# A change to a kernel

A Trainium2 kernel in raw Bass. Each change is traced through the code before it is run; then its result is given, and at the end why.

## The inputs

From the reference program:

~~~python
D_MODEL = 1024
BATCH = 1
SEQ = 256
DEPTH = 2
CHUNK = 64
Q_BLOCK = 128
P_DIM = 256
MLA_HEADS = 8
MLA_NOPE = 64
MLA_ROPE = 32
MLA_V = 64
Q_LORA = 256
KV_LORA = 256
ROPE_BASE = 10000.0
SB_HEADS = 8
SB_DIM = 64
FOX_HEADS = 16
FOX_DIM = 64
D_FF = ((-(-8 * D_MODEL // 3)) + 255) // 256 * 256
DEEPNORM_ALPHA = (2.0 * DEPTH) ** 0.25
DEEPNORM_BETA = (8.0 * DEPTH) ** -0.25
N_EVEN = (DEPTH + 1) // 2
N_ODD = DEPTH // 2
IN_A = Q_LORA + KV_LORA + MLA_ROPE
IN_B = 3 * SB_HEADS * SB_DIM
IN_C = 3 * FOX_HEADS * FOX_DIM + FOX_HEADS
MIX_A = MLA_HEADS * MLA_V + SB_HEADS * SB_DIM
MIX_C = FOX_HEADS * FOX_DIM
DEPTH_2 = 1
D_MIX = D_MODEL
RET_HEADS = 4
RET_DK = 128
RET_DV = 128
RET_CHUNK = 128
NSA_HEADS = 8
NSA_KV_GROUPS = 2
NSA_HPG = NSA_HEADS // NSA_KV_GROUPS
NSA_DH = 64
CMP_LEN = 32
CMP_STRIDE = 16
CMP_HID = 256
SEL_BLOCK = 64
SEL_TOPN = 16
WINDOW = 512
FORCED_SCORE = 1e9
ROPE_THETA = 10000.0
PEER_HEADS = 8
PEER_NKEYS = 128
PEER_TOPK = 16
PEER_DQ = 256
def setup_inputs(seed=0):
    out = dict(first_inputs(seed))
    for name, value in second_inputs(seed + 1).items():
        if name != "x":
            out[name + "_2"] = value
    return out
def setup_inputs(seed=0):
    import zlib
    import numpy as np
    out = dict(_drawn_inputs(seed))
    spreads = {}
    factors = {'a_q_norm': 8.0,
     'a_kv_norm': 8.0,
     'ple_b_gate': 8.0,
     'b_ada_2': 3.448,
     'g_norm_mix_2': 8.0,
     'pe_cmp_k_2': 8.0,
     'pe_cmp_v_2': 8.0,
     'w_cmp_k1_2': 3.569,
     'b_cmp_k1_2': 8.0,
     'w_cmp_k2_2': 3.546,
     'b_cmp_v1_2': 40.966,
     'g_norm_ffn_2': 7.647,
     'g_norm_final_2': 7.789}
    for name, (base, spread) in spreads.items():
        noise = np.random.default_rng([zlib.crc32(name.encode()), seed]).standard_normal(out[name].shape)
        drawn = base * np.exp(spread * noise) if base else spread * noise
        out[name] = __import__('jax').numpy.asarray(drawn.astype(out[name].dtype))
    for name, factor in factors.items():
        out[name] = (out[name] * factor).astype(out[name].dtype)
    return out
~~~

## The kernel

This version passes the check below. Parts that the changes do not touch are left out, as marked.

~~~python
from contextlib import ExitStack
import numpy as np
import concourse.bass as bass
from concourse import mybir
F32 = mybir.dt.float32
F32R = mybir.dt.float32r
U32 = mybir.dt.uint32
ALU = mybir.AluOpType
ACT = mybir.ActivationFunctionType
AX = mybir.AxisListType
ENG = mybir.EngineType
P = 128
S = 256
NT = S // P
D = 1024
KD = D // P
HALF = 512
# ... lines 18 to 20 left out
NH = 8
DH = 64
FOXH = 16
CHUNK = 64
NOPE, ROPE = 64, 32
QKD = NOPE + ROPE
# ... lines 27 to 31 left out
TOPK = 16
FIRST = 36
TB = 4
# ... lines 35 to 61 left out
class Lane:
    def __init__(self, nc, engine, name):
        self.e, self.sem, self.n, self.seen = engine, nc.alloc_semaphore(f"{name}_done"), 0, {}
    def did(self, instruction):
        instruction.then_inc(self.sem, 1)
        self.n += 1
        return (self.sem, self.n)
    def wait(self, *results):
        for r in results:
            if r is None:
                continue
            sem, value = r
            if self.seen.get(id(sem), 0) < value:
                self.e.wait_ge(sem, value)
                self.seen[id(sem)] = value
def build(nc, a, out):
# ... lines 78 to 80 left out
    T, C, V, G = pe.e, act.e, dve.e, pool.e
    lanes = (pe, act, dve, pool)
    base = ExitStack()
    def barrier(who=lanes):
        for lane in who:
            lane.wait(*[(o.sem, o.n) for o in lanes if o.n], used_to_now())
    def release():
        barrier((act, dve, pool))
    def sb(stack, name, shape, dt=F32):
        return stack.enter_context(nc.sbuf_tensor(name, shape, dt))
    def load(engine, dst, src, name):
        sem = nc.alloc_semaphore(f"ld_{name}")
        engine.dma_start(dst, src).then_inc(sem, 16)
        return (sem, 16)
    banks = base.enter_context(nc.psum_tensor("bank", [P, 8 * HALF], F32))
    bank = [banks[:, i * HALF:(i + 1) * HALF] for i in range(8)]
# ... lines 97 to 119 left out
        src = stream[bass.ds(q, 1)].rearrange("a p n -> (a p) n")
# ... lines 121 to 124 left out
    def split_high(q, i=None):
        s, rounds = (0, 0) if i is None else (i * BODY, i * (BODY // RING))
# ... lines 127 to 131 left out
    def split_low(q, i=None, low=V):
        s = 0 if i is None else i * BODY
# ... lines 134 to 144 left out
    def step(products, low=V, hold=False, meantime=None):
# ... lines 146 to 148 left out
        if hold and held["from"] is None:
            held["from"] = q
        if held["from"] is None:
# ... lines 152 to 154 left out
        if held["from"] is None:
            split_low(q + AHEAD, low=low)
            ada_step()
# ... lines 158 to 162 left out
    def held_over():
        n = len(held_pieces())
        held["from"] = None
        for _ in range(n):
            ada_step()
# ... lines 168 to 171 left out
    operand = {"ready": []}
    def need_x(k):
        if operand["ready"]:
            pe.wait(operand["ready"][k // 2])
    first_token = {}
    def two_k(dst, j, nk, left, need, hold=False, by_token=False, meantime=None):
        def products(h, l):
# ... lines 179 to 181 left out
            for a_, b_ in ((0, 0), (0, 1), (1, 0), (1, 1)):
                t, kk = (a_, b_) if by_token else (b_, a_)
                k, ts, cs = ks[kk], slice(t * P, (t + 1) * P), slice(kk * HALF, (kk + 1) * HALF)
                last = mm3(dst[t], (left[0][:, k, ts], left[1][:, k, ts]), (h[:, cs], l[:, cs]), k == 0, k == nk - 1)
                if by_token and t == 0 and kk == 1:
                    first_token["done"] = pe.did(last)
# ... lines 188 to 191 left out
    def project(left, nk, dst, width=HALF, need=no_need, hold=False, by_token=False):
        if width == HALF:
            for j in range(nk // 2):
                done = two_k(dst, j, nk, left, need_x if left[0] is xh else need, hold and 2 * j + 2 == nk,
                             by_token and 2 * j + 2 == nk)
            return done
        def products(h, l):
            for k in range(nk):
                for t in range(NT):
                    ts = slice(t * P, (t + 1) * P)
                    last = mm3(dst[t], (left[0][:, k, ts], left[1][:, k, ts]),
# ... lines 203 to 205 left out
    def feature_piece(dst, low=V):
        def products(h, l):
            for k in range(KD):
                need_x(k)
                last = mm3(dst, (h[:, k * P:(k + 1) * P], l[:, k * P:(k + 1) * P]),
# ... lines 211 to 213 left out
    ada = {"next": None, "turn": 0, "every": 2}
    def ada_step():
        ada["turn"] += 1
        if ada["every"] and ada["turn"] % ada["every"] == 0:
            ada_now()
    def ada_now():
        n = ada["next"]
        if n is None or n > 6 * KD:
            return
        if n < 6 * KD:
            act.wait(ada["done"][n - 2] if n >= 2 else None)
            C.dma_start(ada["tile"][n % 2][:, :], a["w_ada"][n]).then_inc(ada["sem"][n % 2], 16)
        if n >= 1:
            m = n - 1
            t = ada["tile"][m % 2]
            dve.wait((ada["sem"][m % 2], 16 * (m // 2 + 1)), ada["cond"])
            ada["done"].append(dve.did(V.tensor_tensor_reduce(
                out=t[:, :], in0=t[:, :], in1=ada["silu_c"][:, :], scale=1.0, scalar=0.0,
                op0=ALU.mult, op1=ALU.add, accum_out=mod[:, m:m + 1])))
        ada["next"] = n + 1
# ... lines 234 to 246 left out
    def split_banks(banks, turned, gain, bias, tmp, lows):
        operand["ready"] = []
        highs = []
        for j in range(len(banks) + 1):
            if j < len(banks):
                k = 2 * j
                dve.wait(turned[j])
                g = dve.did(V.tensor_scalar(tmp[:, k, :], banks[j][:, 0:S], gain(k), bias(k), ALU.mult, ALU.add))
                act.wait(g)
                g = act.did(C.activation(tmp[:, k + 1, :], banks[j][:, S:2 * S], ACT.Identity, bias=bias(k + 1),
                                         scale=gain(k + 1)))
# ... lines 258 to 260 left out
            if j > 0:
# ... lines 262 to 264 left out
                operand["ready"].append(dve.did(V.tensor_tensor(xl[:, 2 * i:2 * i + 2, :], src, xh[:, 2 * i:2 * i + 2, :],
# ... lines 266 to 272 left out
    def rsqrt(dst, src, eps_added):
        pool.wait(eps_added)
        return pool.did(G.tensor_tensor(dst, src, nhalf[:, 0:src.shape[1]], ALU.pow))
# ... lines 276 to 292 left out
    def layer_norm(z, st, first, y, src, turn_banks, g, b, lows, meanwhile=None):
# ... lines 294 to 301 left out
        n0 = act.did(C.activation(z[:, 0, :], z[:, 0, :], ACT.Identity, bias=ln_nbias[:, 0:1], scale=ln_rstd[:, 0:1]))
# ... lines 303 to 315 left out
        sv0, src = rms["sv0"], ss[:, :, 0]
# ... lines 317 to 330 left out
    def x_block(t, g, r):
        gs = slice(g * HALF, (g + 1) * HALF)
        m = dve.did(V.tensor_tensor(x[:, t, gs], z[:, t, gs], rows[:, r, gs], ALU.mult))
        V.wait_ge(*m)
        return dve.did(V.tensor_tensor(x[:, t, gs], x[:, t, gs], rows[:, r + 1, gs], ALU.add))
    def rope(dst, src, cos, sin, h, d, scope_tiles, ready, free=None):
# ... lines 337 to 343 left out
        dve.wait(*ready, free)
# ... lines 345 to 348 left out
        return pool.did(G.tensor_tensor(dst, tav, tbv, ALU.add)), m
# ... lines 350 to 359 left out
    def new_operand():
        operand["ready"] = [None] * (KD // 2)
    def deliver(j, b, done):
        src = b[:, :].rearrange("p (a t) -> p a t", a=2)
        act.wait(done)
        hi = act.did(C.activation(xh[:, 2 * j:2 * j + 2, :], src, ACT.Copy))
        dve.wait(hi)
        operand["ready"][j] = dve.did(V.tensor_tensor(xl[:, 2 * j:2 * j + 2, :], src, xh[:, 2 * j:2 * j + 2, :],
                                                      ALU.subtract))
    def softmax_stream(units, mask, scale, scores, turns, outs, taken, give, masked, fill, opened=None, closing=None):
# ... lines 370 to 378 left out
        for st in range(len(units) + 3):
            u = st
            if u < len(units):
                _, q, k, v, gate, _, _, ready = units[u]
                b = scores[u % 2]
                pe.wait(masked.get(u - 2), *ready())
                T.matmul(b[:, 0:P], q[:, 0:P], k[:, 0:P], start=True, stop=True, skip_group_check=True)
                scored = pe.did(T.matmul(b[:, P:3 * P], q[:, P:2 * P], k, start=True, stop=True,
                                         skip_group_check=True))
                dve.wait(scored, expd.get(u - 2))
                masked[u] = dve.did(V.scalar_tensor_tensor(sc[u % 2][:, :], b[:, 0:384], scale, mask,
                                                           ALU.mult, ALU.add))
                V.wait_ge(*masked[u])
                V.tensor_reduce(nm[:, u, 0:1], sc[u % 2][:, 0:P], AX.X, ALU.max, negate=True)
                mx = dve.did(V.tensor_reduce(nm[:, u, 1:2], sc[u % 2][:, P:384], AX.X, ALU.max, negate=True))
                act.wait(mx, turned.get(u - 3))
                C.activation(pr[u % 3][:, 0:P], sc[u % 2][:, 0:P], ACT.Exp, bias=nm[:, u, 0:1],
                             accum_out=sums[:, u, 0:1])
                expd[u] = act.did(C.activation(pr[u % 3][:, P:384], sc[u % 2][:, P:384], ACT.Exp,
                                               bias=nm[:, u, 1:2], accum_out=sums[:, u, 1:2]))
            u = st - 1
            if 0 <= u < len(units):
                gate = units[u][4]
                V.wait_ge(*expd[u])
                m = dve.did(V.tensor_scalar(rec[:, u, :], sums[:, u, :], TINY, None, ALU.max))
                V.wait_ge(*m)
                m = dve.did(V.reciprocal(rec[:, u, :], rec[:, u, :]))
                if gate is not None:
                    V.wait_ge(*m)
                    m = dve.did(V.tensor_tensor(rec[:, u, :], rec[:, u, :], gate, ALU.mult))
                pool.wait(m, expd[u])
                V.wait_ge(*m)
                normed[u] = [
                    dve.did(V.tensor_scalar(pr[u % 3][:, 0:P], pr[u % 3][:, 0:P], rec[:, u, 0:1], None, ALU.mult)),
                    pool.did(G.tensor_scalar(pr[u % 3][:, P:384], pr[u % 3][:, P:384], rec[:, u, 1:2], None, ALU.mult))]
            u = st - 2
            if 0 <= u < len(units):
                b = turns[u % 2]
                pe.wait(*normed[u], moved.get(u - 2))
                for c in range(3):
                    last = T.transpose(b[:, c * P:(c + 1) * P], pr[u % 3][:, c * P:(c + 1) * P], ident)
                turned[u] = pe.did(last)
                lane = dve if u % 2 else act
                lane.wait(turned[u], valued.get(u - 2))
                if u % 2:
                    moved[u] = dve.did(V.tensor_copy(pt[u % 2][:, :], b[:, 0:384]))
                else:
                    moved[u] = act.did(C.activation(pt[u % 2][:, :], b[:, 0:384], ACT.Copy))
            u = st - 3
            if 0 <= u < len(units):
                h, _, _, v, _, first, last_of_head, _ = units[u]
                b = outs[h // 4 % len(outs)]
                T.wait_ge(*moved[u])
                if h % 4 == 0 and first:
                    pe.wait(taken.get(h // 4 - len(outs)))
                    if opened:
                        opened(h // 4)
                valued[u] = pe.did(values_T(head_region(b, h), pt[u % 2], v, first and not opened, last_of_head))
                if h % 4 == 3 and last_of_head:
# ... lines 438 to 444 stand in the diff
            pe.wait(*ready, done.get(j - len(banks)))
            for kk in range(2):
                for t in range(NT):
                    s = src[2 * j + kk](t)
# ... lines 449 to 458 stand in the diff
    def cst(nm_, lo=0, n=None):
        b0, e0 = EARLY[nm_]
        return con[:, b0 + lo:(e0 if n is None else b0 + lo + n)]
    layers = ExitStack()
    rows = sb(layers, "rows", [P, 5, D])
    ada["tile"] = [sb(layers, f"ada{i}", [P, D]) for i in range(2)]
    ada["sem"] = [nc.alloc_semaphore(f"ada_landed{i}") for i in range(2)]
    ada["silu_c"] = sb(layers, "silu_c", [P, D])
    ada["done"] = []
    xt_f = sb(layers, "x_feature_major", [P, KD, S])
    z = sb(layers, "z", [P, NT, D])
    ln_mv = sb(layers, "ln_mv", [P, NT, 2])
    ln_var = sb(layers, "ln_var", [P, NT])
    ln_rstd = sb(layers, "ln_rstd", [P, NT])
    ln_nbias = sb(layers, "ln_nbias", [P, 1])
    def load_pair(j):
        return load(sp, xt_f[:, 2 * j:2 * j + 2, :], a["x_fm"][:, 2 * j:2 * j + 2, :], f"x_fm{j}")
    ld_xt = [load_pair(0)]
    load_piece(0, 0)
    ld_xt += [load_pair(j) for j in range(1, KD // 2)]
    for q in range(1, RING):
        load_piece(q, q)
    with sp.Fori(1, pieces // RING) as i:
        for u in range(RING):
            sp.wait_ge(s_low, RING * i + (u - RING + 1))
            load_piece(u, RING * i + u)
    for q in range(pieces - pieces % RING, pieces):
        sp.wait_ge(s_low, q - RING + 1)
        load_piece(q % RING, q)
    zero_set = dve.did(V.memset(z[:, 0, 0:S], 0.0))
    half_set = dve.did(V.memset(nhalf[:, :], -0.5))
    T.wait_ge(*zero_set)
    for _ in range(13):
        idle = T.matmul(bank[7][:, 0:S], z[:, 0, 0:P], z[:, 0, 0:S], start=True, stop=True, skip_group_check=True)
    idled = pe.did(idle)
    for j in range(KD // 2):
        js = slice(2 * j, 2 * j + 2)
        act.wait(ld_xt[j])
        hi = act.did(C.activation(xh[:, js, :], xt_f[:, js, :], ACT.Copy))
        dve.wait(hi)
        operand["ready"].append(dve.did(V.tensor_tensor(xl[:, js, :], xt_f[:, js, :], xh[:, js, :], ALU.subtract)))
        if j < AHEAD:
            split(j)
    ld_keep = load(C, keep[:, :], a["keep"], "keep")
    ld_vec = load(C, vec[:, :], a["vec"], "vec")
    def load_behind(used, dst, src, nm_):
        G.wait_ge(s_used, used)
        return load(G, dst, src, nm_)
    def load_tables(used, first, after):
        lo, hi = EARLY[first][0], EARLY[after][0] if after else EARLY["_size"]
        return load_behind(used, con[:, lo:hi], a["early"][:, lo:hi], f"tables_{first}")
    ld_rope = load_tables(1, "cos_a", "chunked")
    later = {"masks": load_tables(7, "chunked", "causal")}
    def mixer_a():
        scope = ExitStack()
        sbv = sb(scope, "sb_v", [P, NT, HALF])
        va = sb(scope, "va", [P, NT, HALF])
        qT = sb(scope, "qa_T", [P, NH, S])
        kT = sb(scope, "ka_T", [P, NH, S])
# ... lines 518 to 530 left out
        ka = sb(scope, "ka", [P, NT, NH, QKD])
# ... lines 532 to 535 left out
        moved, absd, ex = {}, {}, {}
        def sb_piece(kind, m, b, free):
# ... lines 538 to 540 left out
            dst, scale = (sqT, DH ** -0.5) if kind == "q" else (skT, 1.0)
            moved[kind, m] = act.did(C.activation(dst[:, m, :], bank[b][:, 0:S], ACT.Copy, scale=scale))
# ... lines 543 to 547 left out
        def sb_first(h, b, free):
# ... lines 549 to 551 left out
            absd[h] = act.did(C.activation(az[h % 2][:, :], bank[b][:, 0:384], ACT.Abs))
            C.wait_ge(*absd[h])
            ex[h] = act.did(C.activation(lz[:, h, :], az[h % 2][:, :], ACT.Exp, scale=-1.0))
        y = project((xh, xl), KD, bank[0:2])
        for lane in lanes:
            lane.wait(ld_keep, ld_rope, ld_vec, half_set)
# ... lines 558 to 582 left out
                    last = T.transpose(bank[3 + j][:, kk * S + t * P:kk * S + (t + 1) * P], cn[:, t, k * P:(k + 1) * P], ident)
            turned.append(pe.did(last))
        for k in range(4):
            dve.wait(turned[k // 2])
            g = dve.did(V.tensor_scalar(cT[:, k, :], bank[3 + k // 2][:, (k % 2) * S:(k % 2 + 1) * S],
                                        vcol("qkv_norm", k), None, ALU.mult))
        C.wait_ge(*g)
        hi = act.did(C.activation(ch[:, :, :], cT, ACT.Copy))
        V.wait_ge(*hi)
        c_in = dve.did(V.tensor_tensor(cl[:, :, :], cT, ch[:, :, :], ALU.subtract))
        pe.wait(krc)
        for t in range(NT):
            last = T.transpose(bank[2][:, S + t * ROPE:S + (t + 1) * ROPE], kr_f[:, t * P:(t + 1) * P], ident[0:ROPE, 0:ROPE])
        tk = pe.did(last)
        sb_piece("q", 1, 7, None)
        rd, kr_read = None, None
        for t in range(NT):
            rd, kr_read = rope(kr_t[:, t:t + 1, :],
                               bank[2][:, S + t * ROPE:S + (t + 1) * ROPE].rearrange("p (h d) -> p h d", h=1),
                               cst("cos_a", t * ROPE, ROPE), cst("sin_a", t * ROPE, ROPE), 1, ROPE, rt, [tk], rd)
        pool.wait(rd)
        for t in range(NT):
            kc = pool.did(G.tensor_copy(ka[:, t, :, NOPE:QKD], kr_t[:, t:t + 1, :].broadcast_to([P, NH, ROPE])))
        later["c"] = load_behind(8, ada["silu_c"][:, :], a["c"].broadcast_to([P, D]), "c")
        sb_piece("k", 1, 5, moved["q", 0])
        pe.wait(c_in)
        y = project((ch[:, 0:2, :], cl[:, 0:2, :]), 2, bank[0:2])
        act.wait(y, c_in)
        for t in range(NT):
            qn = act.did(C.activation(qa[:, t, :, 0:NOPE], bank[t][:, :].rearrange("p (h d) -> p h d", h=NH), ACT.Copy))
        pe.wait(moved["k", 0], kr_read)
        y = project((ch[:, 0:2, :], cl[:, 0:2, :]), 2, [bank[2][:, 0:256], bank[6][:, 0:256]], 256)
        for t, b in ((0, 2), (1, 6)):
            qr, q_read = rope(qa[:, t, :, NOPE:QKD], bank[b][:, 0:256].rearrange("p (h d) -> p h d", h=NH),
                              cst("cos_a", t * ROPE, ROPE), cst("sin_a", t * ROPE, ROPE), NH, ROPE, rt, [y], kc if t == 0 else qr)
        y = project((ch[:, 2:4, :], cl[:, 2:4, :]), 2, bank[3:5])
        C.wait_ge(*y)
        for t in range(NT):
            kn = act.did(C.activation(ka[:, t, :, 0:NOPE], bank[3 + t][:, :].rearrange("p (h d) -> p h d", h=NH), ACT.Copy))
        pe.wait(moved["q", 1], qn)
        y = project((ch[:, 2:4, :], cl[:, 2:4, :]), 2, [bank[7][:, :], bank[0][:, :]])
        C.wait_ge(*y)
        for t, b in ((0, 7), (1, 0)):
            vn = act.did(C.activation(va[:, t, :], bank[b][:, :], ACT.Copy))
        sb_first(0, 5, moved["k", 1])
        sb_piece("q", 2, 2, q_read)
        sb_first(1, 1, qn)
        sb_piece("k", 2, 6, q_read)
        sb_first(2, 5, ex[0])
        pe.wait(qr, qn)
        q1 = pair_turn(qT[:, 0:4, :], [lambda t, h=h: qa[:, t, h, :] for h in range(0, 4)], [vn], [bank[7], bank[0]])
        sb_piece("q", 3, 3, kn)
        sb_first(3, 1, ex[1])
        q2 = pair_turn(qT[:, 4:8, :], [lambda t, h=h: qa[:, t, h, :] for h in range(4, 8)], [q1], [bank[7], bank[0]])
        sb_piece("k", 3, 4, kn)
        sb_first(4, 5, ex[2])
        pe.wait(kc, kn)
        k1 = pair_turn(kT[:, 0:4, :], [lambda t, h=h: ka[:, t, h, :] for h in range(0, 4)], [q2], [bank[7], bank[0]])
        sb_first(5, 1, ex[3])
        pe.wait(moved["q", 2], moved["k", 2])
# ... lines 643 to 666 stand in the diff
        def give(j, b, done):
            deliver(j, b, done)
            return operand["ready"][j]
        def sb_softplus(h):
            V.wait_ge(*scored[h])
            dve.wait(ln)
            s1 = dve.did(V.scalar_tensor_tensor(lz[:, h, :], zb[h % 2][:, 0:384], 0.0, lz[:, h, :], ALU.max, ALU.add))
            V.wait_ge(*s1)
            spz[h] = dve.did(V.tensor_tensor(lz[:, h, :], lz[:, h, :], cst("past_neg"), ALU.mult))
        def sb_sums(h):
            b = zb[h % 2]
            T.wait_ge(*spz[h])
            T.matmul(b[:, 0:384], cst("suffix"), lz[:, h, :], start=False, stop=False, skip_group_check=True)
            cum[h] = pe.did(T.matmul(b[:, P:S], ones, lz[:, h, S:384], start=False, stop=True, skip_group_check=True))
        def sb_left(h):
            V.wait_ge(*cum[h])
            dve.wait(weighed.get(h - 2))
            left[h] = dve.did(V.scalar_tensor_tensor(az[h % 2][:, :], zb[h % 2][:, 0:384], 0.0, cst("past_add"),
                                                     ALU.min, ALU.add))
            C.wait_ge(*left[h])
            act.wait(valued.get(h - 2))
            weighed[h] = act.did(C.activation(wz[h % 2][:, :], az[h % 2][:, :], ACT.Exp))
        def sb_values(h):
            T.wait_ge(*weighed[h])
            if h % 4 == 0:
                pe.wait(operand["ready"][2 + h // 4 - 1] if h else sv_in)
            valued[h] = pe.did(values_T(head_region(bank[7], h), wz[h % 2],
                                        [sbv[:, s, h * DH:(h + 1) * DH] for s in range(2)]))
# ... lines 695 to 701 stand in the diff
            if 0 <= st - 1 < NH:
                sb_sums(st - 1)
            if 0 <= st - 2 < NH:
                sb_values(st - 2)
            if st < NH:
                sb_softplus(st)
            if 0 <= st - 1 < NH:
# ... lines 709 to 715 stand in the diff
        heads_scope.close()
    def mixer_c(st, norm):
        scope = ExitStack()
        qT = sb(scope, "foxq_T", [P, FOXH, S])
        kT = sb(scope, "foxk_T", [P, FOXH, S])
        vv = sb(scope, "fox_v", [P, NT, D])
        fz = sb(scope, "fox_f", [FOXH, S])
        fa = sb(scope, "fox_a", [FOXH, S])
        fe = sb(scope, "fox_e", [FOXH, S])
        fone = sb(scope, "fox_one", [FOXH, S])
        fcum = sb(scope, "fox_cum", [FOXH, S])
        qone = pool.did(G.memset(qT[DH:DH + 1, :, :], 1.0))
        copied = {}
        dve.wait(later["tables"])
        mh = sb(scope, "fox_mix_h", [P, KD, S], F32R)
        ml = sb(scope, "fox_mix_l", [P, KD, S], F32R)
        mixed, masked, split_mix, emptied = {}, {}, {}, {}
        QV = 256
        def give(j, b, done):
            src = b[:, :].rearrange("p (a t) -> p a t", a=2)
            C.wait_ge(*done)
            hi = act.did(C.activation(mh[:, 2 * j:2 * j + 2, :], src, ACT.Copy))
            V.wait_ge(*hi)
            return dve.did(V.tensor_tensor(ml[:, 2 * j:2 * j + 2, :], src, mh[:, 2 * j:2 * j + 2, :], ALU.subtract))
        def v_piece(c, half, b):
            def products(h, l):
                for kk in range(4):
                    k = 4 * half + kk
                    need_x(k)
                    for t in range(NT):
                        ts = slice(t * P, (t + 1) * P)
                        last = mm3(bank[b][:, t * QV:(t + 1) * QV], (xh[:, k, ts], xl[:, k, ts]),
                                   (h[:, kk * QV:(kk + 1) * QV], l[:, kk * QV:(kk + 1) * QV]), k == 0 and t == 0, k == KD - 1)
                return last
            if half == 0:
                pe.wait(emptied.get(b))
            y = step(products)
            if half == 1:
                C.wait_ge(*y)
                emptied[b] = act.did(C.activation(vv[:, :, c * QV:(c + 1) * QV],
                                                  bank[b][:, :].rearrange("p (t c) -> p t c", t=NT), ACT.Copy))
        def head_piece(kind, m, b):
            dst = qT if kind == "q" else kT
            pe.wait(emptied.get(b))
            y = feature_piece(bank[b][:, 0:S])
            C.wait_ge(*y)
            for odd in range(2):
                emptied[b] = copied[kind, 2 * m + odd] = act.did(
                    C.activation(dst[0:DH, 2 * m + odd, :], bank[b][odd * DH:(odd + 1) * DH, 0:S], ACT.Copy))
        def out_piece(g, j):
            b = bank[6:8] if g == 0 else bank[0:2]
            if j == 0 and g == 0:
                pe.wait(emptied[6], emptied[7])
            if j == 0 and g == 1:
                pe.wait(masked[FOXH - 2], masked[FOXH - 1])
            last = g == 1 and j == KD // 2 - 1
            mixed[g] = two_k(b, j, KD, (mh, ml), lambda k: pe.wait(split_mix[k // 2]), hold=j == KD // 2 - 1, by_token=last)
        V.memset(fone[:, :], 1.0)
        f = feature_piece(bank[4][:, 0:S])
# ... lines 775 to 779 left out
        ex = act.did(C.activation(fe[:, :], fa[:, :], ACT.Exp, scale=-1.0))
# ... lines 781 to 791 left out
        ld_cum = load(G, kT[DH:DH + 1, :, :], fcum[:, :], "fox_cum")
# ... lines 793 to 834 left out
        units = [(h, qT[0:DH + 1, h, :], kT[0:DH + 1, h, :], [vv[:, s, h * DH:(h + 1) * DH] for s in range(2)],
# ... lines 836 to 844 left out
        norm(first_token["done"], mixed[1], bank[0:2])
        for lane in (act, dve, pool):
            lane.wait(*before_norm)
        inner.close()
        scope.close()
    def ffn(st, scope, layer):
        hh = sb(scope, f"h_high{layer}", [P, KF, S], F32R)
        hl = sb(scope, f"h_low{layer}", [P, KF, S], F32R)
        sg = [sb(scope, f"silu{layer}_{i}", [P, S]) for i in range(3)]
        hf = [sb(scope, f"h_full{layer}_{i}", [P, S]) for i in range(3)]
        s_silu = nc.alloc_semaphore(f"silu_done{layer}")
        s_gate = nc.alloc_semaphore(f"gate_steps{layer}")
        q0 = pos["q"]
        def products_side_by_side():
            T.wait_ge(s_low, q0 + 2)
            for k in range(KD):
                need_x(k)
                for piece in range(2):
                    h, l = wh[(q0 + piece) % AHEAD], wl[(q0 + piece) % AHEAD]
                    last = mm3(bank[3 * piece][:, 0:S], (h[:, k * P:(k + 1) * P], l[:, k * P:(k + 1) * P]),
                               (xh[:, k, :], xl[:, k, :]), k == 0, k == KD - 1)
                    if k == KD - 1:
                        last.then_inc(s_used, 1)
        def tile(u, i):
            n3 = 0 if i is None else i * 3
            s = 0 if i is None else i * BODY
            q = q0 + 2 * u
            ga, gb = bank[u % 3], bank[3 + u % 3]
            for piece, g in ((0, ga), (1, gb)):
                if piece == 0:
                    if i is not None or u >= 3:
                        T.wait_ge(s_gate, 3 * n3 + 3 * (u - 3) + 1 if i is not None else 3 * (u - 3) + 1)
                def products(h, l, g=g):
                    for k in range(KD):
                        if i is None:
                            need_x(k)
                        last = mm3(g[:, 0:S], (h[:, k * P:(k + 1) * P], l[:, k * P:(k + 1) * P]),
                                   (xh[:, k, :], xl[:, k, :]), k == 0, k == KD - 1)
                    return last
                if u or i is not None:
                    piece_ops(q + piece, s, products)
                elif piece == 0:
                    products_side_by_side()
                split(q + piece + AHEAD, i)
                if piece == 0:
                    C.wait_ge(s_used, s + (q + 1))
                    if i is not None or u >= 3:
                        C.wait_ge(s_gate, 3 * n3 + 3 * (u - 3) + 1)
                    C.activation(sg[u % 3][:, :], ga[:, 0:S], ACT.Silu).then_inc(s_silu, 1)
            V.wait_ge(s_used, s + (q + 2))
            V.wait_ge(s_silu, n3 + (u + 1))
            V.tensor_tensor(hf[u % 3][:, :], sg[u % 3][:, :], gb[:, 0:S], ALU.mult).then_inc(s_gate, 1)
            V.wait_ge(s_gate, 3 * n3 + (3 * u + 1))
            row = u if i is None else bass.ds(n3 + u, 1)
            hrow = hh[:, row, :] if i is None else hh[:, row, :].rearrange("p a t -> p (a t)")
            lrow = hl[:, row, :] if i is None else hl[:, row, :].rearrange("p a t -> p (a t)")
            V.tensor_copy(hrow, hf[u % 3][:, :]).then_inc(s_gate, 1)
            V.wait_ge(s_gate, 3 * n3 + (3 * u + 2))
            V.tensor_tensor(lrow, hf[u % 3][:, :], hrow, ALU.subtract).then_inc(s_gate, 1)
        pf = sb(scope, f"p_f{layer}", [P, 2, S])
        phh = sb(scope, f"p_h{layer}", [P, 2, S], F32R)
        pll = sb(scope, f"p_l{layer}", [P, 2, S], F32R)
        pool.wait((dve.sem, dve.n), (act.sem, act.n), (pe.sem, pe.n))
# ... lines 908 to 913 stand in the diff
                C.wait_ge(*ld_p)
                h = act.did(C.activation(phh[:, :, :], pf[:, :, :], ACT.Copy))
                V.wait_ge(*h)
                p_ready = dve.did(V.tensor_tensor(pll[:, :, :], pf[:, :, :], phh[:, :, :], ALU.subtract))
            else:
                ada_now()
        if layer == 0:
            later["rows01"] = load_rows(0, 2, xd)
        else:
            later["rows23"] = load_rows(2, 4, (s_used, q0 + 20))
            later["rows4"] = load_rows(4, 5, (s_used, q0 + 32))
        with nc.Fori(3, KF // 3, engines=(ENG.PE, ENG.Activation, ENG.DVE)) as i:
            for u in range(3):
                tile(u, i)
        for u in range(3 * (KF // 3), KF):
            tile(u, None)
            ada_now()
# ... lines 931 to 937 stand in the diff
        if layer == 1:
            while ada["next"] <= 6 * KD:
                ada_now()
            V.wait_ge(*ada["done"][-1])
            mb = dve.did(V.tensor_tensor(mod[:, :], mod[:, :], vcol("b_ada", 0, 6 * KD), ALU.add))
            V.wait_ge(*mb)
            V.scalar_tensor_tensor(gains[:, 0:KD], mod[:, KD:2 * KD], 1.0, vcol("g_mix", 0, KD), ALU.add, ALU.mult)
            V.scalar_tensor_tensor(gains[:, KD:2 * KD], mod[:, 4 * KD:5 * KD], 1.0, vcol("g_ffn", 0, KD), ALU.add, ALU.mult)
        y = project((hh, hl), KF, sums[2:4], need=gated_in, hold=True, by_token=True)
        return first_token["done"], y, sums, (phh, pll, p_ready)
    GATES, PROJS = ([bank[3], bank[5]], [bank[6], bank[7]]), ([bank[0], bank[2]], [bank[1], bank[4]])
    LAST = [bank[0], bank[2], bank[3], bank[5]]
    def ple_product(g, p_in):
        phh, pll, p_ready = p_in
        pe.wait(p_ready)
        return two_k(PROJS[g], 0, 2, (phh, pll), no_need, hold=True, by_token=g == 1)
    def ple(scope, layer, p_in, product0, ss):
        u = sb(scope, f"ple_u{layer}", [P, NT, D])
        sig, done, ready = {}, {}, []
        def gate_sum(g, t, y):
            gs = slice(g * HALF, (g + 1) * HALF)
            V.wait_ge(*y)
            b = dve.did(V.tensor_tensor(u[:, t, gs], GATES[g][t][:, :], rows[:, 4, gs], ALU.add))
            C.wait_ge(*b)
            sig[t, g] = act.did(C.activation(u[:, t, gs], u[:, t, gs], ACT.Sigmoid))
        def gated(g, t, y, between=None):
            gs = slice(g * HALF, (g + 1) * HALF)
            V.wait_ge(*sig[t, g])
            V.wait_ge(*y)
            m = dve.did(V.tensor_tensor(u[:, t, gs], u[:, t, gs], PROJS[g][t][:, :], ALU.mult))
            if between:
                between()
            V.wait_ge(*m)
            done[t, g] = dve.did(V.tensor_tensor(x[:, t, gs], x[:, t, gs], u[:, t, gs], ALU.add))
        def square(g, t):
            gs = slice(g * HALF, (g + 1) * HALF)
            C.wait_ge(*done[t, g])
            return act.did(C.activation(z[:, t, gs], x[:, t, gs], ACT.Square, accum_out=ss[:, t, g:g + 1]))
        def turn_half(g):
            out = []
            for t in range(NT):
                T.wait_ge(*done[max(t, 1 - g), g])
                for k in range(4):
                    last = T.transpose(LAST[2 * g + k // 2][:, (k % 2) * S + t * P:(k % 2) * S + (t + 1) * P],
                                       x[:, t, (4 * g + k) * P:(4 * g + k + 1) * P], ident)
                    if t == 1 and k % 2:
                        out.append(pe.did(last))
            return out
        def split_half(g, turned):
            his = []
            for j in range(2):
                src = LAST[2 * g + j][:, :].rearrange("p (a t) -> p a t", a=2)
                js = slice(4 * g + 2 * j, 4 * g + 2 * j + 2)
                C.wait_ge(*turned[j])
                his.append(act.did(C.activation(xh[:, js, :], src, ACT.Copy)))
            for j in range(2):
                src = LAST[2 * g + j][:, :].rearrange("p (a t) -> p a t", a=2)
                js = slice(4 * g + 2 * j, 4 * g + 2 * j + 2)
                V.wait_ge(*his[j])
                ready.append(dve.did(V.tensor_tensor(xl[:, js, :], src, xh[:, js, :], ALU.subtract)))
# ... lines 998 to 1009 left out
        if layer == 1:
            square(0, 0)
        two_k(GATES[1], 2, KD, (xh, xl), need_x)
        if layer == 0:
# ... lines 1014 to 1017 left out
        gate_sum(1, 0, first_token["done"])
        y1 = ple_product(1, p_in)
        T.wait_ge(*done[1, 0])
        keep_running(LAST[2] if layer == 0 else LAST[0], 9 if layer == 0 else 16)
        gate_sum(1, 1, y)
        if layer == 0:
            split_high(held["from"] + AHEAD)
            gated(1, 0, first_token["done"])
# ... lines 1026 to 1028 left out
            operand["ready"] = ready
# ... lines 1030 to 1032 left out
        else:
            rms_begin(ss, 1, s_)
            gated(1, 0, first_token["done"])
# ... lines 1036 to 1038 left out
    def load_rows(lo, hi, read):
        G.wait_ge(*read)
        return load(G, rows[:, lo:hi, :], a["rows1"][lo:hi].unsqueeze(0).broadcast_to([P, hi - lo, D]), f"rows1_{lo}")
    ada["next"] = None
    for layer in range(2):
        ada["every"] = 0
        scope = ExitStack()
        st = sb(scope, f"stats_mix{layer}", [P, NT, 2, 6])
        def norm1(first, y, src, layer=layer, st=st):
            dve.wait(later["rows" if layer == 0 else "rows01"])
            if layer == 0:
                dve.wait(idled)
            keep_running(bank[4], 19)
            layer_norm(z, st, first, y, src, bank[4:8], f"ln1_g{layer}", f"ln1_b{layer}", (3,) if layer == 0 else (-1, 3))
        if layer == 1:
            mixer_c(st, norm1)
        else:
            mixer_a()
            ada["every"] = 0
            dve.wait(later["x"])
# ... lines 1059 to 1062 left out
            norm1(first_token["done"], y, bank[2:4])
        scope.close()
        ada["every"] = 0
        scope = ExitStack()
        st = sb(scope, f"stats{layer}", [P, NT, 2, 6])
        first, y, sums, p_in = ffn(st, scope, layer)
# ... lines 1069 to 1071 left out
        if layer == 1:
            dve.wait(later["rows23"], later["rows4"])
        layer_norm(z, st, first, y, sums[2:4], sums, f"ln2_g{layer}", f"ln2_b{layer}", (0, 1), meanwhile)
        ada["every"] = 0
        ss = sb(scope, f"rms_ss{layer}", [P, NT, 4])
        ple(scope, layer, p_in, product["ple"], ss)
        if layer == 0:
            release()
            scope.close()
    def rms_operand(which, src, banks, dst, tmp):
        rr, r = rms["rr"], rms["powers"]
        C.wait_ge(*r[0])
        n0 = act.did(C.activation(dst[:, 0, :], src[:, 0, :], ACT.Copy, scale=rr[:, 0:1]))
# ... lines 1085 to 1087 left out
        for gs in (slice(0, HALF), slice(HALF, D)):
            n1.append(dve.did(V.tensor_scalar(dst[:, 1, gs], src[:, 1, gs], rr[:, 1:2], None, ALU.mult)))
        if which:
            keep_running(banks[0], 20)
        turned = turn_halves(dst, banks, (n0, n0), n1)
# ... lines 1093 to 1095 left out
        split_banks(banks, turned, lambda k: gains[:, which * KD + k:which * KD + k + 1],
# ... lines 1097 to 1101 left out
    def row_of(row, dg, ready):
        T.wait_ge(*ready)
# ... lines 1104 to 1120 left out
    QC = 256
# ... lines 1122 to 1134 left out
    kT = {n: sb(inner, f"kT_{n}", [P, 2, S]) for n in kdup}
# ... lines 1136 to 1166 left out
    def quarter(b, left, k0, need, by_token=False, meantime=None):
        two_banks = isinstance(b, tuple)
        def products(h, l):
            for k in range(k0, k0 + 4):
                need(k)
            for n_ in range(8):
                t, kk = (n_ // 4, n_ % 4) if by_token else (n_ % 2, n_ // 2)
                k, ts, cs = k0 + kk, slice(t * P, (t + 1) * P), slice(kk * QC, (kk + 1) * QC)
                dst = b[t][:, 0:QC] if two_banks else b[:, t * QC:(t + 1) * QC]
                last = mm3(dst, (left[0][:, k, ts], left[1][:, k, ts]), (h[:, cs], l[:, cs]),
                           k == 0 and (t == 0 or two_banks), k == KD - 1)
                if by_token and t == 0 and kk == 3:
                    first_token["done"] = pe.did(last)
# ... lines 1180 to 1188 left out
        src = by_token(b)[:, :, 0:h * d].rearrange("p t (h d) -> p t h d", h=h)
# ... lines 1190 to 1205 left out
    def turn_quarter(n, r, b, dst, free):
# ... lines 1207 to 1210 left out
        tr = pe.did(last)
        C.wait_ge(*tr)
        turned_in[n] = act.did(C.activation(dst, b[:, :].rearrange("p (a t) -> p a t", a=2), ACT.Copy))
    def turn_key(n, b, ready, free):
        pe.wait(ready, free)
# ... lines 1216 to 1219 left out
        tr = pe.did(last)
        C.wait_ge(*tr)
        turned_in[n] = act.did(C.activation(kT[n][:, :, :], b[:, :].rearrange("p (a t) -> p a t", a=2), ACT.Copy))
# ... lines 1223 to 1228 left out
    def windows(n, pe_name):
        dve.wait(turned_in[n], (act.sem, act.n))
        V.tensor_copy(shifted[0:DH, :, :], kT[n][0:DH, :, :])
        V.memset(shifted[DH:P, :, S - 1:S], 0.0)
        sh = dve.did(V.tensor_copy(shifted[DH:P, :, 0:S - 1], kT[n][DH:P, :, 1:S]))
# ... lines 1234 to 1291 left out
    def give(j, b, done):
        src = b[:, :].rearrange("p (a t) -> p a t", a=2)
        C.wait_ge(*done)
# ... lines 1295 to 1462 left out
    def copied_out(n, dst, c, kind, b, y):
        C.wait_ge(*y)
        copied[n] = act.did(C.activation(dst[:, :, c * QC:(c + 1) * QC], by_token(b), kind))
# ... lines 1466 to 1470 left out
    def fill(st):
# ... lines 1472 to 1536 left out
        elif st == 13:
            copied_out("rg0", rg, 0, ACT.Silu, bank[7], product["rg0"])
# ... lines 1539 to 1544 left out
        elif st == 15:
            copied_out("rg1", rg, 1, ACT.Silu, bank[7], product["rg1"])
# ... lines 1547 to 1555 left out
    for h in range(NH):
        rows_ = slice((h % 2) * DH, (h % 2 + 1) * DH)
        for branch, kn, vt in ((1, "ks", nvs), (2, "kw", nvw)):
            units.append((h, nqT[rows_, h // 2, :], kT[kn][rows_, h // 4, :],
# ... lines 1560 to 1564 left out
    stream_scope = softmax_stream(units, cst("causal"), DH ** -0.5, bank[0:2], bank[2:4], [bank[4]], {},
                                  lambda g, b, done: give(2 + g, b, done), masked, fill, opened, closing)
# ... lines 1567 to 1577 left out
    def square_quarter(g, t, ready):
        gs = slice(g * QC, (g + 1) * QC)
        C.wait_ge(*ready)
# ... lines 1581 to 1595 left out
    V.wait_ge(*first_token["done"])
# ... lines 1597 to 1616 left out
    WA = sb(peer, "weighted", [P, NE, S])
# ... lines 1618 to 1622 left out
    def carve(*shape, dt=F32):
# ... lines 1624 to 1626 left out
        if dt is not F32:
# ... lines 1628 to 1651 left out
    def lead_tile(u, i):
        n = 0 if i is None else i * BODY
        down(q0 + u, n, u, n, first=i is None and u < 3)
        split(q0 + u + AHEAD, i, low=G)
        C.wait_ge(s_used, n + (q0 + u + 1))
        row = WA[:, u, :] if i is None else WA[:, bass.ds(n + u, 1), :].rearrange("p a t -> p (a t)")
# ... lines 1658 to 1661 left out
    def feature_pair(dst):
        q = pos["q"]
        T.wait_ge(s_low, q + 2)
        for k in range(KD):
            need_x(k)
            for i in range(2):
                h, l = wh[(q + i) % AHEAD], wl[(q + i) % AHEAD]
                last = mm3(dst[i], (h[:, k * P:(k + 1) * P], l[:, k * P:(k + 1) * P]), (xh[:, k, :], xl[:, k, :]),
# ... lines 1670 to 1716 left out
    rows = bank[7].rearrange("p (n w k) -> p n w k", w=2, k=TOPK)
# ... lines 1718 to 1733 left out
    for lo, n_a, n_b in ((0, 1, 16), (1, 3, 8), (4, 4, 4), (8, 8, 1)):
        m = dve.did(V.tensor_tensor(cand[:, :, at:at + n_a * n_b].rearrange("p n (a b) -> p n a b", b=n_b),
                                    rows[:, :, 0, lo:lo + n_a].unsqueeze(3).broadcast_to([P, NT * PH, n_a, n_b]),
# ... lines 1737 to 1774 left out
    c3 = banks[:, 0:4 * HALF].rearrange("p (n k) -> p n k", k=TOPK)
    c4 = banks[:, 0:4 * HALF].rearrange("p (h k a) -> p h k a", h=PH, a=TOPK)
# ... lines 1777 to 1799 left out
    def turn_route(n_, src, ready, dst):
        pe.wait(ready)
# ... lines 1802 to 1805 left out
        return act.did(C.activation(dst[:, :], bank[1 + n_][:, 0:S], ACT.Copy))
# ... lines 1807 to 1826 left out
    def weights_in(g):
        C.wait_ge(s_oi, g + 1)
        for k in range(TB):
            row = oh_j[g % 2][:, k, :]
            last = C.activation(row, row, ACT.Copy, scale=wT[:, TB * g + k:TB * g + k + 1])
# ... lines 1832 to 1846 left out
    def route_multiply(g):
        hi = FIRST + g + 1
        dst = WA[:, 0:hi, TB * g:TB * g + TB]
        V.wait_ge(s_wc, g + 1)
        V.wait_ge(s_gelu, hi)
        V.tensor_tensor(dst, dst, by_tile(g)[:, 0:hi, :], ALU.mult).then_inc(s_wm, 1)
# ... lines 1853 to 1913 left out
    def parts(u, n, used, s):
        if used is not None:
# ... lines 1916 to 1934 left out
    def pair(u, i):
        n, s = (0, 0) if i is None else (i * PB, i * BODY)
# ... lines 1937 to 1939 left out
        weigh(q, s, u, n, first=i is None and u < 3)
        V.wait_ge(s_weighed, n + u)
        parts(u + 1, n, None if i is None and u < 2 else q - 2, s)
        if i is None and u == 0:
# ... lines 1944 to 1959 left out
    def last_tile(v, i):
        n = 0 if i is None else i * BODY
        u, q = NE - LEAD + v, q2 + v
        if i is not None or u + 2 < NE:
            parts(u + 2, n, q, n)
        up(q, n, u, n)
        if i is not None or q + AHEAD < pieces:
# ... lines 1967 to 2041 left out
        both = lambda v: v.reshape(NT, P, d).transpose(1, 0, 2).reshape(P, NT * d)
# ... lines 2043 to 2081 left out
def layouts(i):
# ... lines 2083 to 2121 left out
    k2, v2 = g["w_cmp_k2_2"][0], g["w_cmp_v2_2"][0]
    cmp2 = np.concatenate([k2, k2, v2], 1).reshape(2, P, P + DH).transpose(1, 0, 2)
# ... lines 2124 to 2144 left out
~~~

## The check

Each version is built for the chip and then run in the instruction-level simulator with its race detector on. The run must end, and the outputs must be finite and agree with the reference within bounds. A version can fail by a data race, a semaphore race, a deadlock, NaN or inf, wrong values, a read of memory that it has not written, or a refusal by the build. The simulator fills memory that was never written with NaN and refuses most reads of bytes that still belong to an earlier tile.

## Change 1, to the kernel above

~~~diff
--- before.py
+++ after.py
@@ -438,7 +438,7 @@
                     taken[h // 4] = give(h // 4, b, closing(h // 4) if closing else valued[u])
             fill(st)
         return scope
-    def pair_turn(dst, src, ready, banks, scale=1.0):
+    def pair_turn(dst, src, ready, banks, scale=1.0, lane=None):
         done = {}
         for j in range(len(src) // 2):
             b = banks[j % len(banks)]
@@ -449,10 +449,13 @@
                     last = T.transpose(b[0:s.shape[1], kk * S + t * P:kk * S + (t + 1) * P], s, ident)
             tr = pe.did(last)
             rows = s.shape[1]
-            act.wait(tr)
-            done[j] = act.did(C.activation(dst[0:rows, 2 * j:2 * j + 2, :],
-                                           b[0:rows, :].rearrange("p (a t) -> p a t", a=2), ACT.Copy,
-                                           scale=scale))
+            src_ = b[0:rows, :].rearrange("p (a t) -> p a t", a=2)
+            if lane is dve:
+                V.wait_ge(*tr)
+                done[j] = dve.did(V.tensor_copy(dst[0:rows, 2 * j:2 * j + 2, :], src_))
+            else:
+                C.wait_ge(*tr)
+                done[j] = act.did(C.activation(dst[0:rows, 2 * j:2 * j + 2, :], src_, ACT.Copy, scale=scale))
         return done[len(src) // 2 - 1]
     early = ExitStack()
     con = sb(early, "con", [P, EARLY["_size"]])
@@ -643,24 +646,20 @@
         y = project((xh, xl), KD, [bank[2][:, :], bank[6][:, :]])
         sb_first(6, 5, ex[4])
         sb_first(7, 1, ex[5])
-        k2 = pair_turn(kT[:, 4:8, :], [lambda t, h=h: ka[:, t, h, :] for h in range(4, 8)], [k1], [bank[7], bank[0]])
-        C.wait_ge(*y)
+        k2 = pair_turn(kT[:, 4:8, :], [lambda t, h=h: ka[:, t, h, :] for h in range(4, 8)], [k1], [bank[7], bank[0]], lane=dve)
+        V.wait_ge(*y)
         for t, b in ((0, 2), (1, 6)):
-            sv_in = act.did(C.activation(sbv[:, t, :], bank[b][:, :], ACT.Copy))
+            sv_in = dve.did(V.tensor_copy(sbv[:, t, :], bank[b][:, :]))
         for h0 in range(0, NH, 2):
             act.wait(ex[h0 + 1])
             ln = act.did(C.activation(lz[:, h0:h0 + 2, :], lz[:, h0:h0 + 2, :], ACT.Ln, bias=1.0))
         release()
         scope.close()
-        ada["next"] = 0
-        ada["every"] = 1
         for lane in (pe, dve):
             lane.wait(later["masks"])
         later["x"] = load_behind(pos["q"], x[:, :, :], a["x_tm"], "x_tm")
         later["rows"] = load_behind(pos["q"], rows[:, :, :], a["rows0"].unsqueeze(0).broadcast_to([P, 5, D]), "rows0")
         later["tables"] = load_tables(pos["q"], "causal", None)
-        act.wait(later["c"])
-        ada["cond"] = act.did(C.activation(ada["silu_c"][:, :], ada["silu_c"][:, :], ACT.Silu))
         new_operand()
         mixed, masked, scored, spz, cum, left, weighed, valued = {}, {}, {}, {}, {}, {}, {}, {}
         zb = [bank[5], bank[6]]
@@ -695,7 +694,6 @@
             if h % 4 == 3:
                 deliver(2 + h // 4, bank[7], valued[h])
         def fill(st):
-            ada_step()
             if st < NH:
                 pe.wait(left.get(st - 2))
                 scored[st] = sb_scores(st, zb[st % 2], False)
@@ -709,7 +707,7 @@
                 sb_left(st - 1)
         units = [(h, qT[0:QKD, h, :], kT[0:QKD, h, :], [va[:, s, h * DH:(h + 1) * DH] for s in range(2)],
                   None, True, True, lambda: (q2, k2)) for h in range(NH)]
-        pe.wait(vn, k2, sv_in)
+        pe.wait(vn, k2)
         inner = softmax_stream(units, cst("chunked"), QKD ** -0.5, bank[0:2], bank[2:4], [bank[4]], mixed, give, masked, fill)
         release()
         inner.close()
@@ -908,6 +906,10 @@
         ld_p = load(G, pf[:, :, :], a["p_fm"][layer], f"p{layer}")
         for u in range(9):
             tile(u, None)
+            if u == 0 and layer == 0:
+                act.wait(later["c"])
+                ada["cond"] = act.did(C.activation(ada["silu_c"][:, :], ada["silu_c"][:, :], ACT.Silu))
+                ada["next"] = 0
             if u < 4:
                 xd = x_block(u % 2, u // 2, 0)
             elif u == 4:
@@ -931,7 +933,7 @@
         pos["q"] = q0 + 2 * KF
         sums = [bank[6], bank[7], bank[1], bank[4]]
         gated_in = lambda k: pe.wait((s_gate, 3 * max(k + 1, KF - 2)))
-        ada["every"] = 2 - layer
+        ada["every"] = 1
         y = project((hh, hl), KF, sums[0:2], need=gated_in)
         for t in range(NT):
             residual_half(z, st, 0, t, y, sums[t])
~~~

### Trace

**Step 1. The hunks, in order.**
- `pair_turn` gains `lane=None`. With `lane is dve`, a DVE `tensor_copy` replaces the ACT copy. The ACT path swaps `act.wait(tr)` for `C.wait_ge(*tr)`.
- In `mixer_a`, `k2` (banks 7 and 0, into `kT[:,4:8]`) moves to DVE, and so does `sv_in` (banks 2 and 6, into `sbv`). The ada start and the Silu of `silu_c` are dropped.
- `fill` loses `ada_step()`.
- `pe.wait(vn, k2, sv_in)` becomes `pe.wait(vn, k2)`.
- `ffn` gains the Silu of `silu_c` and `ada["next"] = 0` after tile 0 of layer 0.
- `ada["every"] = 1` replaces `2 - layer`.

**Step 2. Operands of the new DVE copies.** `V.tensor_copy(dst[0:rows, 2*j:2*j+2, :], src_)` reads fp32 PSUM, 2 x 256 elements in one bank, rows 0 to 95 (QKD = 96), and writes SBUF. It has one PSUM input, which VectorE may read. The shapes agree, and `scale` is 1.0 for this call, so dropping it loses nothing. `sv_in` copies [P, 512] from one bank, likewise legal.

**Step 3. Order inside the `k2` call.** There are four heads, so j = 0, 1 on banks 7 and 0. The PE waits `k1`, ACT's last copy out of those same two banks, and then transposes. DVE waits `tr` and copies. The result is `done[1]`, whose count also includes `done[0]`. Unit 0 writes bank 0 after `pe.wait(... q2, k2)`, so the DVE read of bank 0 is ordered before that write. `kT[:,0:4]` is covered by the earlier PE wait on `k1`. The operands of the stream are sound.

**Step 4. What did the old wait carry?** The old ACT order was `absd[6]` (reads bank 5), `ex[6]`, `absd[7]` (reads bank 1), `ex[7]`, the two `k2` copies, then two `sv_in` copies (read banks 2 and 6). A PE wait on ACT's `k2` count therefore also ordered the reads of banks 5 and 1. A wait on `sv_in` ordered banks 2 and 6 as well.

After the change, `vn` is an ACT count taken before `sb_first(0, ...)`, and `k2` is a DVE count. `sv_in` lies after `k2` on DVE. The question is which PE wait now covers banks 5, 1 and 6.

**Step 5. PE's newest knowledge of ACT.** Walking the PE queue:
- `sb_first(6, 5, ex[4])` and `sb_first(7, 1, ex[5])` receive frees no newer than `ex[5]`.
- `k2`'s transposes wait `k1`, which is older still.
- `release()` is `barrier((act, dve, pool))`, so it adds no wait to PE.
- `for lane in (pe, dve): lane.wait(later["masks"])` waits on a table load issued behind `s_used` 7, not on these copies.
- `pe.wait(vn, k2)` adds `k2`.

Could `k2` carry ACT's progress through DVE? Before those copies DVE waits `tr`, a PE result. Its earlier split work belongs to the projection, which is emitted before `sb_first(6, ...)`. Nothing printed makes DVE's `k2` follow `absd[6]` or `absd[7]`. DVE's wait on `ln` and its share of `release()` both come after `k2`.

**Step 6. First trip, st = 0.** Unit 0 waits `masked.get(-2)` = None and `q2, k2`, then writes bank 0. The later stages have u < 0. `fill(0)` runs `pe.wait(left.get(-2))` = None and `sb_scores(0, zb[0], False)`, with `zb = [bank[5], bank[6]]`. The PE writes bank 5.

The last reader of bank 5 is `absd[6] = act.did(C.activation(az[0], bank[5][:, 0:384], ACT.Abs))`. By step 5 no printed PE wait reaches that count. The body of `sb_scores` is left out; its printed arguments carry no free result. So this ACT read and PE write of one bank are not ordered by any printed wait.

**Step 7. Second trip, st = 1.** Unit 1 has `b = scores[1]` = bank 1 and waits `masked.get(-1)` = None and `q2, k2`. Its matmuls write bank 1, which `absd[7]` reads on ACT, with no wait between.

Stage `st - 1` holds no PE work. `fill(1)` waits `left.get(-1)` = None and runs `sb_scores(1, zb[1])`, which writes bank 6. The reader there is DVE's second `sv_in` copy, `sbv[:, 1, :]` from `bank[6]`. PE has waited DVE only up to `k2`, two increments short.

`sb_sums(0)`, whose `spz[0]` wait would imply the later DVE progress, is emitted after that write. `sb_values(0)`, with `pe.wait(... sv_in)`, comes at st = 2, also after it.

The Trainium skill's PSUM page says that TensorE writing and another engine reading one bank and quadrant at once raises a collision, and that the hardware does not arbitrate. Queue order within DVE says nothing about when PE starts.

**Step 8. The other new accesses of the attention.** Bank 2 is next written by the transposes of unit 0 at st = 2, after `pe.wait(*normed[0], ...)`. The DVE part of `normed[0]` follows `sv_in` in count, so bank 2 is ordered. `sbv` is read by `sb_values(0)`, which waits `sv_in`; its last count covers both halves. Bank 7 is covered by `k2`, and bank 4 by `k1`, which is later on ACT than `moved["k", 3]`.

**Step 9. The ada move.** KF = 2816/128 = 22. In layer 0, tile 0 is followed by `act.wait(later["c"])`, the Silu and `next = 0`, before the first printed `ada_now()` (u = 5). `ada["cond"]` therefore exists before n = 1 uses it.

Tile parity is guarded by `ada["done"][n - 2]` and the semaphore value 16*(m//2+1). In layer 1, `while ada["next"] <= 6 * KD` flushes to n = 48 before `mod` is used, so a slower or faster `every` loses no column. No fault appears here.

**Step 10. Weighing.** Three unordered pairs remain: PE's write of bank 5 against `absd[6]`, PE's write of bank 1 against `absd[7]`, and PE's write of bank 6 against `sv_in`. The bank 6 pair is the clearest, since the new count sits directly beyond the one awaited. In the simulator the reads may often finish in time, so numbers could come out right, but the order is missing and a race detector should report it. The hidden lines of `sb_scores` and of the stream's opening are the main doubt. The forecast is a data race in PSUM at the start of the attention stream.

Verdict before the run: it fails with a data race (chance of passing: 10 in 100).

### Result

The version failed with a data race.

~~~text
PsumBankConflict: PSUM bank conflict (core 0): PE WRITE(bank) and the earlier Activation READ(bank) both use PSUM bank 5, partitions 0-31, and nothing orders them: the earlier instruction is Activation instruction #69 and engine PE is only synchronized with Activation instructions through #68.
Prior Instruction I-830 : ACT Activation wait:S[pe_done]>=17 out=[dt.float32@sb_a0_set:[[384, 128], [1, 384]]] in=[dt.float32@bank_set+2560:[[4096, 128], [1, 384]], 0, 1, 0] func=ActivationFunctionType.Abs  update:S[act_done]++1
Current Instruction I-897 :  PE Matmult out=[dt.float32@bank_set+2560:[[4096, 128], [1, 256]]] in=[dt.float32@sbq_T_set:[[1024, 64], [1, 256]], dt.float32@sbk_T_set:[[1024, 64], [1, 128]]] start_tensor_calc=True stop_tensor_calc=False tile_size=(64, 128) tile_position=(0, 0) 
~~~

## Trying a fix

Steps 5 and 6 found this: Activation #69 is `absd[6]` on bank 5, and the Matmult is `sb_scores(0, zb[0], False)`. Step 7's pairs, bank 1 with `absd[7]` and bank 6 with `sv_in`, need the same repair at `pe.wait(vn, k2)`.

~~~diff
--- before.py
+++ after.py
@@ -708,5 +708,5 @@
         units = [(h, qT[0:QKD, h, :], kT[0:QKD, h, :], [va[:, s, h * DH:(h + 1) * DH] for s in range(2)],
                   None, True, True, lambda: (q2, k2)) for h in range(NH)]
-        pe.wait(vn, k2)
+        pe.wait(vn, k2, absd[7], sv_in)
         inner = softmax_stream(units, cst("chunked"), QKD ** -0.5, bank[0:2], bank[2:4], [bank[4]], mixed, give, masked, fill)
         release()
~~~

ACT's count at `absd[7]` also covers `absd[6]`, so banks 5 and 1 are free before the stream. `sv_in` frees bank 6 and contains `k2`'s DVE count. All awaited work is emitted earlier and needs no later PE result, so no deadlock follows. No memory is added. The remaining risk is a second fault in left-out lines or in the moved ada work, which step 9 found sound. Chance of passing: 88 in 100.

The patched version passed the check.

The run confirms that one wait covering the ACT and DVE reads clears the race check; the patched version was not run on a chip. The patch cures the fault and keeps the change whole. It gives up an overlap: unit 0 now waits for `absd[7]` and `sv_in`, needed only at st = 1. `pe.wait` in `fill`, before `sb_scores`, could hold the `sv_in` wait.

## Why change 1 failed

The rule is in the Trainium skill's PSUM page and the message: two engines on one bank and quadrant must be ordered. Before the change, `pe.wait(vn, k2, sv_in)` supplied that order, because `k2` and `sv_in` were ACT counts taken after both `Abs` reads.

On a chip, the hardware does not arbitrate; an overlap raises `PSUM_COLLISION` and corrupts reads. A chip is exposed whenever the two overlap; the overlap itself is not run.

The trace in hindsight. Steps 4 to 6 decided it: they asked which PE wait still carried ACT's reads once `k2` and `sv_in` moved to DVE, and they hold. Step 6 left a doubt about the omitted body of `sb_scores`; the message settles it for bank 5. The bank 1 and bank 6 pairs of step 7 were never reported, as the check stopped at bank 5; the patched version orders both, through `absd[7]` and `sv_in`.

To carry over. When a result that another engine waits on moves to a different engine, list the earlier accesses on the old engine that its count covered, and check that each is still ordered before the next access that conflicts with it. In PSUM, that is any access by another engine to the same bank and quadrant.
